# 3x3 convolution of 16 images in bf16, plus a residual

A Trainium2 kernel in Tile, and a series of changes to it. Each change is traced through the code, then its result is given.

The kernel convolves 16 images of 64 channels, held as eight pairs on 128 partitions. ScalarE casts each image from `xr` into a bf16 tile `xp` that keeps odd rows on the lower 64 partitions and even rows on the upper 64, and TensorE runs six weight blocks over four of the eight PSUM banks, giving both output-row parities at once. VectorE adds the result into the residual tile `ro[p]`, which is then stored. Inside one critical section explicit semaphores order everything: `s_x` and `s_r` for loads, `s_pack` for casts, `s_bank` for free PSUM halves, `s_conv` for finished convolutions and `s_add` for adds. The raw weights first occupy the start of `ro[7]` as `wdup`, are transposed on TensorE into `ps[0]`, and `s_wt` holds back the last residual load until they have been read.

## The reference

~~~python
import numpy as np
def setup_inputs():
    batch, c_in, h, w, c_out, k = 16, 64, 64, 64, 64, 3
    return {
        "x": np.random.randn(batch, c_in, h, w).astype(np.float32),
        "weight": np.random.randn(c_out, c_in, k, k).astype(np.float32) * 0.1,
        "residual": np.random.randn(batch, c_out, h, w).astype(np.float32),
    }
def reference(x: np.ndarray, weight: np.ndarray, residual: np.ndarray) -> np.ndarray:
    batch, c_in, h, w = x.shape
    c_out, _, k, _ = weight.shape
    pad = k // 2
    x_pad = np.pad(x, ((0, 0), (0, 0), (pad, pad), (pad, pad)), mode='constant')
    output = np.zeros((batch, c_out, h, w), dtype=np.float32)
    for b in range(batch):
        for co in range(c_out):
            for ci in range(c_in):
                for kh in range(k):
                    for kw in range(k):
                        output[b, co] += weight[co, ci, kh, kw] * x_pad[b, ci, kh:kh+h, kw:kw+w]
    return (output + residual).astype(np.float32)
import numpy as _np_drawn
_drawn = setup_inputs
def setup_inputs():
    _np_drawn.random.seed(180759298)
    return _drawn()
~~~

## The kernel

This version passes the check below.

~~~python
from contextlib import ExitStack
import concourse.bass as bass
import concourse.tile as tile
from concourse import bass_utils, mybir
from concourse._compat import with_exitstack
FP32 = mybir.dt.float32
BF16 = mybir.dt.bfloat16
ADD = mybir.AluOpType.add
PE = mybir.EngineType.PE
@with_exitstack
def kernel_body(
    ctx: ExitStack,
    tc: tile.TileContext,
    x: bass.AP,
    weight: bass.AP,
    residual: bass.AP,
    out: bass.AP,
):
    nc = tc.nc
    B, C, H, W = x.shape
    CO = weight.shape[0]
    K = weight.shape[2]
    assert C == 64 and CO == 64 and K == 3 and H == 64 and W == 64 and B == 16
    NPIX = H * W
    NPAIR = B // 2
    J = H // 2
    JC = 8
    NCHUNK = J // JC
    NXR = 3
    NXP = 4
    NEARLY = 5
    res_bc = residual.rearrange("b c h w -> (b c) (h w)")
    out_bc = out.rearrange("b c h w -> (b c) (h w)")
    x_bc = x.rearrange("b c h w -> (b c) (h w)")
    w_flat = weight.rearrange("co ci kh kw -> co (ci kh kw)")
    pool = ctx.enter_context(tc.tile_pool(name="pool", bufs=1))
    psum = ctx.enter_context(tc.tile_pool(name="psum", bufs=1, space=bass.MemoryType.PSUM))
    ident = pool.tile([64, 64], FP32)
    ro = [pool.tile([128, NPIX], FP32, name=f"ro{p}") for p in range(NPAIR)]
    xr = [pool.tile([128, NPIX], FP32, name=f"xr{i}") for i in range(NXR)]
    xp = [pool.tile([128, J + 1, W], BF16, name=f"xp{i}") for i in range(NXP)]
    wdup = ro[NPAIR - 1][0:64, 0:1152].rearrange("p (d f) -> p d f", d=2)
    wl = pool.tile([128, 2, 3, 2, 64], BF16)
    ps = [psum.tile([128, NCHUNK, JC, W], FP32, name=f"ps{i}") for i in range(2)]
    sem = lambda name: tc.alloc_semaphore(name)
    s_w = sem("s_w")
    s_x = [sem(f"s_x{p}") for p in range(NPAIR)]
    s_r = [sem(f"s_r{p}") for p in range(NPAIR)]
    s_out = sem("s_out")
    s_id = sem("s_id")
    s_wt = sem("s_wt")
    s_pack = sem("s_pack")
    s_bank = sem("s_bank")
    s_conv = sem("s_conv")
    s_add = sem("s_add")
    def load_x(p):
        nc.sync.dma_start(out=xr[p % NXR][:, :], in_=x_bc[128 * p : 128 * p + 128, :]).then_inc(s_x[p], 16)
    def load_ro(p):
        nc.sync.dma_start(out=ro[p][:, :], in_=res_bc[128 * p : 128 * p + 128, :]).then_inc(s_r[p], 16)
    def store(p):
        return nc.sync.dma_start(out=out_bc[128 * p : 128 * p + 128, :], in_=ro[p][:, :])
    def matmul(out_, lhsT, rhs, start, stop, ldweights):
        e = nc.tensor
        if ldweights:
            return e.matmul(out=out_, lhsT=lhsT, rhs=rhs, start=start, stop=stop, skip_group_check=True)
        return e.add_instruction(
            mybir.InstMatmult(
                name=nc.get_next_instruction_name(),
                engine=PE,
                ins=[e.lower_ap(rhs), e.lower_ap(lhsT)],
                outs=[e.lower_ap(out_)],
                start_tensor_calc=start,
                stop_tensor_calc=stop,
                tile_size=(128, 128),
                tile_position=(0, 0),
                bass_skip_group_check=True,
                ldweights=False,
            )
        )
    with tc.tile_critical(no_gpsimd_drain=True):
        for p in range(NPAIR):
            if p >= NXR:
                nc.sync.wait_ge(s_conv, 2 * (p - NXR) + 2)
            load_x(p)
            if p == NPAIR - 1:
                nc.sync.wait_ge(s_wt, 2)
            load_ro(p)
        for p in range(NEARLY):
            nc.sync.wait_ge(s_add, 2 * p + 3)
            store(p).then_inc(s_out, 16)
        nc.gpsimd.memset(ident[:, :], 0.0).then_inc(s_id, 1)
        nc.gpsimd.wait_ge(s_id, 1)
        nc.gpsimd.affine_select(
            out=ident[:, :],
            in_=ident[:, :],
            compare_op=mybir.AluOpType.not_equal,
            fill=1.0,
            base=0,
            pattern=[[-1, 64]],
            channel_multiplier=1,
        ).then_inc(s_id, 1)
        nc.scalar.dma_start(out=wdup[:, 0, :], in_=w_flat[:, :]).then_inc(s_w, 16)
        for n in range(B):
            p, im = divmod(n, 2)
            hp = slice(64 * im, 64 * im + 64)
            x4 = xr[p % NXR].rearrange("q (j two w) -> q j two w", two=2, w=W)
            t = xp[n % NXP]
            if im == 0:
                nc.scalar.wait_ge(s_x[p], 16)
            if n >= NXP:
                nc.scalar.wait_ge(s_conv, n - NXP + 1)
            nc.scalar.copy(out=t[64:128, 0:J, :], in_=x4[hp, :, 0, :])
            nc.scalar.copy(out=t[0:64, 1 : J + 1, :], in_=x4[hp, :, 1, :]).then_inc(s_pack, 1)
        for t in xp:
            nc.vector.memset(t[0:64, 0, :], 0.0)
            nc.vector.memset(t[64:128, J, :], 0.0)
        nc.vector.memset(wl[0:64, 0, :, 1, :], 0.0)
        nc.vector.memset(wl[64:128, 1, :, 0, :], 0.0)
        nc.vector.wait_ge(s_w, 16)
        nc.vector.tensor_copy(out=wdup[:, 1, :], in_=wdup[:, 0, :]).then_inc(s_wt, 1)
        nc.vector.wait_ge(s_wt, 2)
        tpf = ps[0].rearrange("p c j w -> p (c j) w")
        blocks = ((0, 0, 0, 0), (1, 0, 0, 1), (1, 0, 1, 0), (0, 1, 0, 2), (0, 1, 1, 1), (1, 1, 1, 2))
        for half, d, par, kh in blocks:
            hp = slice(64 * half, 64 * half + 64)
            i = nc.vector.tensor_copy(out=wl[hp, d, :, par, :], in_=tpf[hp, 3 * kh : 3 * kh + 3, :])
        i.then_inc(s_bank, 2)
        for n in range(B):
            p, im = divmod(n, 2)
            hp = slice(64 * im, 64 * im + 64)
            o4 = ro[p].rearrange("q (j two w) -> q j two w", two=2, w=W)
            psj = ps[n % 2].rearrange("q c j w -> q (c j) w")
            if im == 0:
                nc.vector.wait_ge(s_r[p], 16)
            nc.vector.wait_ge(s_conv, n + 1)
            for par in range(2):
                i = nc.vector.tensor_tensor(
                    out=o4[hp, :, par, :], in0=psj[64 * par : 64 * par + 64, :, :], in1=o4[hp, :, par, :], op=ADD
                )
                i.then_inc(s_add if par == 0 or n == B - 1 else s_bank, 1)
        nc.tensor.wait_ge(s_id, 2)
        nc.tensor.wait_ge(s_wt, 1)
        wdup3 = wdup.rearrange("p d (ci t) -> p (d ci) t", t=9)
        for t in range(9):
            i = nc.tensor.transpose(out=ps[0][:, t // 8, t % 8, :], in_=wdup3[:, :, t], identity=ident[:, :])
        i.then_inc(s_wt, 1)
        with nc.Fori(0, B // NXP, 1, engines=[PE]):
            for n in range(NXP):
                nc.tensor.wait_ge(s_bank, 1).then_inc(s_bank, -1)
                nc.tensor.wait_ge(s_pack, 1).then_inc(s_pack, -1)
                order = [(1, 0), (1, 1), (0, 0), (0, 1), (2, 0), (2, 1)]
                for i, (kw, d) in enumerate(order):
                    xlo, xhi = max(0, 1 - kw), min(W, W + 1 - kw)
                    for c in range(NCHUNK):
                        j0 = JC * c
                        m = matmul(
                            ps[n % 2][:, c, :, xlo:xhi],
                            wl[:, d, kw, :, :].rearrange("q r c -> q (r c)"),
                            xp[n][:, j0 + d : j0 + d + JC, xlo + kw - 1 : xhi + kw - 1],
                            i == 0,
                            i == len(order) - 1,
                            c == 0,
                        )
                m.then_inc(s_conv, 1)
    for p in range(NEARLY, NPAIR):
        store(p)
    with tc.tile_critical(sync_engine=mybir.EngineType.Pool, no_gpsimd_drain=True):
        nc.gpsimd.wait_ge(s_out, 16 * NEARLY)
_INS = ['x', 'weight', 'residual']
_OUTS = [((16, 64, 64, 64), 'float32')]
def kernel(**inputs):
    import numpy as _np
    import concourse.bacc as _bacc
    import concourse.tile as _tile
    from concourse import mybir as _mybir
    from concourse.bass_utils import run_bass_kernel_spmd as _run
    nc = _bacc.Bacc("TRN2", target_bir_lowering=False, num_devices=1)
    arrays, args = {}, []
    for name in _INS:
        a = _np.ascontiguousarray(inputs[name])
        if a.dtype.kind in "iu":
            a = a.astype(_np.int64)
        arrays[f"in_{name}_dram"] = a
        args.append(nc.dram_tensor(f"in_{name}_dram", a.shape, _mybir.dt.from_np(a.dtype), kind="ExternalInput").ap())
    for i, (shape, dtype) in enumerate(_OUTS):
        dt = _mybir.dt.from_np(_np.dtype(dtype))
        args.append(nc.dram_tensor(f"out_{i}_dram", shape, dt, kind="ExternalOutput").ap())
    with _tile.TileContext(nc) as tc:
        kernel_body(tc, *args)
    r = _run(nc, [arrays], core_ids=[0])
    got = tuple(r.results[0][f"out_{i}_dram"] for i in range(len(_OUTS)))
    return got[0]
~~~

## The check

Each version is built for the chip and then run in the instruction-level simulator with its race detector on. The run must end, and the outputs must be finite and agree with the reference within bounds. A version can fail by a data race (a PSUM bank conflict among them), a semaphore race, a deadlock, NaN or inf, wrong values, a read of memory that it has not written, or a refusal by the build. The simulator fills memory that was never written with NaN and refuses most reads of bytes that still belong to an earlier tile. Tile gives a tile its slot at its first write; tiles of one tag take their slots in the order in which the code first writes them, while other ready work may be reordered; a deadlock over slots is found when the kernel is built.

## Change 1, to the kernel above

~~~diff
--- before.py
+++ after.py
@@ -54,9 +54,9 @@
     s_conv = sem("s_conv")
     s_add = sem("s_add")
     def load_x(p):
-        nc.sync.dma_start(out=xr[p % NXR][:, :], in_=x_bc[128 * p : 128 * p + 128, :]).then_inc(s_x[p], 16)
+        nc.sync.dma_start(out=xr[p % NXR][:, :], in_=x_bc[128 * p : 128 * p + 128, :]).then_inc(s_x[p % NXR], 16)
     def load_ro(p):
-        nc.sync.dma_start(out=ro[p][:, :], in_=res_bc[128 * p : 128 * p + 128, :]).then_inc(s_r[p], 16)
+        nc.sync.dma_start(out=ro[p][:, :], in_=res_bc[128 * p : 128 * p + 128, :]).then_inc(s_r[p % NXR], 16)
     def store(p):
         return nc.sync.dma_start(out=out_bc[128 * p : 128 * p + 128, :], in_=ro[p][:, :])
     def matmul(out_, lhsT, rhs, start, stop, ldweights):
@@ -80,11 +80,13 @@
     with tc.tile_critical(no_gpsimd_drain=True):
         for p in range(NPAIR):
             if p >= NXR:
-                nc.sync.wait_ge(s_conv, 2 * (p - NXR) + 2)
+                nc.sync.wait_ge(s_add, 2 * (p - NXR) + 2)
             load_x(p)
             if p == NPAIR - 1:
                 nc.sync.wait_ge(s_wt, 2)
             load_ro(p)
+            if p == 0:
+                nc.sync.dma_start(out=wdup[:, 0, :], in_=w_flat[:, :]).then_inc(s_w, 16)
         for p in range(NEARLY):
             nc.sync.wait_ge(s_add, 2 * p + 3)
             store(p).then_inc(s_out, 16)
@@ -99,17 +101,16 @@
             pattern=[[-1, 64]],
             channel_multiplier=1,
         ).then_inc(s_id, 1)
-        nc.scalar.dma_start(out=wdup[:, 0, :], in_=w_flat[:, :]).then_inc(s_w, 16)
         for n in range(B):
             p, im = divmod(n, 2)
             hp = slice(64 * im, 64 * im + 64)
             x4 = xr[p % NXR].rearrange("q (j two w) -> q j two w", two=2, w=W)
             t = xp[n % NXP]
             if im == 0:
-                nc.scalar.wait_ge(s_x[p], 16)
+                nc.scalar.wait_ge(s_x[p % NXR], 16 * (p // NXR + 1))
+            i = nc.scalar.copy(out=t[64:128, 0:J, :], in_=x4[hp, :, 0, :])
             if n >= NXP:
-                nc.scalar.wait_ge(s_conv, n - NXP + 1)
-            nc.scalar.copy(out=t[64:128, 0:J, :], in_=x4[hp, :, 0, :])
+                i._wait_ge(s_conv, n - NXP + 1)
             nc.scalar.copy(out=t[0:64, 1 : J + 1, :], in_=x4[hp, :, 1, :]).then_inc(s_pack, 1)
         for t in xp:
             nc.vector.memset(t[0:64, 0, :], 0.0)
@@ -131,12 +132,13 @@
             o4 = ro[p].rearrange("q (j two w) -> q j two w", two=2, w=W)
             psj = ps[n % 2].rearrange("q c j w -> q (c j) w")
             if im == 0:
-                nc.vector.wait_ge(s_r[p], 16)
-            nc.vector.wait_ge(s_conv, n + 1)
+                nc.vector.wait_ge(s_r[p % NXR], 16 * (p // NXR + 1))
             for par in range(2):
                 i = nc.vector.tensor_tensor(
                     out=o4[hp, :, par, :], in0=psj[64 * par : 64 * par + 64, :, :], in1=o4[hp, :, par, :], op=ADD
                 )
+                if par == 0:
+                    i._wait_ge(s_conv, n + 1)
                 i.then_inc(s_add if par == 0 or n == B - 1 else s_bank, 1)
         nc.tensor.wait_ge(s_id, 2)
         nc.tensor.wait_ge(s_wt, 1)
~~~

The change puts the x and residual loads on rotating `s_x` and `s_r` semaphores with cumulative thresholds, gates reloads on `s_add`, issues the weight load from `nc.sync`, and attaches the `s_conv` waits to instructions. Two things are to be checked: whether each load's increments on a reused `s_x` or `s_r` follow a wait on the previous load, and whether the `s_add` gate implies `xr[p % NXR]` was fully read.

`load_x` and `load_ro` increment entry `p % NXR`, so entry 0 takes pairs 0, 3 and 6 and reaches 16, 32 and 48, the values of `16 * (p // NXR + 1)`. From p = 3 on, `nc.sync` first waits for `s_add` at `2 * (p - NXR) + 2`, the parity-0 add of image 2(p-3)+1. VectorE works in order, so its `s_r` wait for pair p-3, made one image earlier, is past.

That add carries `i._wait_ge(s_conv, n + 1)`, so TensorE has finished image 2(p-3)+1 and consumed its `s_pack` increment. The increment sits on ScalarE's second copy, behind the `s_x` wait and the pair's other three copies in a FIFO queue. The slot is therefore read and the old `s_x` wait is past.

The weight load on `nc.sync` is the only source of `s_w`, and `nc.sync.wait_ge(s_wt, 2)` still holds `load_ro(7)` until `wdup` has been read. The largest gate, 10, needs pairs 0 to 4, all issued before it. The second copy and the second add of each image carry no wait, but they stay behind the first in their in-order queues.

Verdict: it passes the check.

Result: the version passed the check.

## Change 2, to the kernel above

~~~diff
--- before.py
+++ after.py
@@ -138,7 +138,7 @@
                     out=o4[hp, :, par, :], in0=psj[64 * par : 64 * par + 64, :, :], in1=o4[hp, :, par, :], op=ADD
                 )
                 i.then_inc(s_add if par == 0 or n == B - 1 else s_bank, 1)
-        nc.tensor.wait_ge(s_id, 2)
+        nc.tensor.wait_ge(s_id, 1)
         nc.tensor.wait_ge(s_wt, 1)
         wdup3 = wdup.rearrange("p d (ci t) -> p (d ci) t", t=9)
         for t in range(9):
~~~

The change lowers the threshold of the TensorE wait on `s_id` ahead of the weight transposes from 2 to 1. Two things are to be checked: whether `s_id` at 1 means that `ident` holds the finished identity matrix, and whether the wait on `s_wt` orders the `affine_select` on `ident` before the transposes that read it.

`s_id` gets two increments, both from Pool. The first is on `nc.gpsimd.memset(ident[:, :], 0.0).then_inc(s_id, 1)`; then comes `nc.gpsimd.wait_ge(s_id, 1)`, and then the `affine_select` that writes `fill=1.0` on the diagonal of `ident` and adds the second. At a count of 1 the tile holds only zeros, and the instruction that writes the ones has just become free to start. `nc.tensor.wait_ge(s_id, 1)` passes at this very point.

The other wait ahead of the transposes is `nc.tensor.wait_ge(s_wt, 1)`. The first increment of `s_wt` is on VectorE's copy into `wdup[:, 1, :]`, which follows VectorE's zero fills and `nc.vector.wait_ge(s_w, 16)`. `s_w` is raised by the weight DMA. Neither VectorE nor that DMA waits for Pool, so this chain says nothing about `affine_select`.

All nine transposes read `identity=ident[:, :]`, and TensorE can start them while Pool is still writing the tile. That is a data race on `ident`.

Verdict: it fails with a data race.

Result: the version failed with a data race.

~~~text
RaceCondition: Single-core race (core 0)
READ(ident_61) without proper synchronization with prior op WRITE(ident_61) which is Pool instruction #7, but this READ is only synchronized with Pool instructions through #5.
Prior Instruction I-116 :  PL TensorScalarAffineSelect out=[dt.float32@ident_61_set:[[64, 64], [1, 64]]] in=[R[Pool_val_1065353216_117], dt.float32@ident_61_set:[[64, 64], [1, 64]]] base=0 pattern=[[-1, 64]] channel_multiplier=1 compare_op=AluOpType.not_equal fill_value=nan  update:S[s_id]++1
Current Instruction I-249 :  PE Matmult wait:S[s_wt]>=1 out=[dt.float32@ps0_78_set:[[2048, 128], [1, 64]]] in=[dt.float32@ident_61_set:[[64, 64], [1, 64]], dt.float32@ro7_69_set:[[4096, 64], [9, 128]]] start_tensor_calc=True stop_tensor_calc=True is_transpose=True tile_size=(64, 128) tile_position=(0, 0) 
~~~

## Change 3, on top of change 1

This one passes the check and is taken as given; some later changes start from it.

~~~diff
--- before.py
+++ after.py
@@ -1,3 +1,4 @@
+import copy
 from contextlib import ExitStack
 import concourse.bass as bass
 import concourse.tile as tile
@@ -44,8 +45,8 @@
     ps = [psum.tile([128, NCHUNK, JC, W], FP32, name=f"ps{i}") for i in range(2)]
     sem = lambda name: tc.alloc_semaphore(name)
     s_w = sem("s_w")
-    s_x = [sem(f"s_x{p}") for p in range(NPAIR)]
-    s_r = [sem(f"s_r{p}") for p in range(NPAIR)]
+    s_x = [sem(f"s_x{i}") for i in range(NXR)]
+    s_r = [sem(f"s_r{i}") for i in range(NXR)]
     s_out = sem("s_out")
     s_id = sem("s_id")
     s_wt = sem("s_wt")
@@ -54,7 +55,7 @@
     s_conv = sem("s_conv")
     s_add = sem("s_add")
     def load_x(p):
-        nc.sync.dma_start(out=xr[p % NXR][:, :], in_=x_bc[128 * p : 128 * p + 128, :]).then_inc(s_x[p % NXR], 16)
+        return nc.sync.dma_start(out=xr[p % NXR][:, :], in_=x_bc[128 * p : 128 * p + 128, :]).then_inc(s_x[p % NXR], 16)
     def load_ro(p):
         nc.sync.dma_start(out=ro[p][:, :], in_=res_bc[128 * p : 128 * p + 128, :]).then_inc(s_r[p % NXR], 16)
     def store(p):
@@ -77,16 +78,31 @@
                 ldweights=False,
             )
         )
+    def to_the_front(dma):
+        def fixed(ap):
+            t = ap.bass_ap.tensor.name
+            return mybir.PhysicalAccessPattern(
+                ap=ap.ap, offset=ap.bass_ap.offset, dtype=ap.dtype, memref=t, memsetref=t + "_set", bass_ap=ap.bass_ap
+            )
+        front = nc.main_func.blocks[0].instructions
+        here = nc.cur_bb.bb.instructions
+        ins = here.pop()
+        assert ins.name == dma.ins.name
+        at = next(
+            i for i, e in enumerate(front) if e.engine == mybir.EngineType.SP and isinstance(e, mybir.InstDrain)
+        )
+        front.insert(at, copy.replace(ins, ins=[fixed(a) for a in ins.ins], outs=[fixed(a) for a in ins.outs]))
     with tc.tile_critical(no_gpsimd_drain=True):
+        nc.sync.dma_start(out=wdup[:, 0, :], in_=w_flat[:, :]).then_inc(s_w, 16)
         for p in range(NPAIR):
             if p >= NXR:
                 nc.sync.wait_ge(s_add, 2 * (p - NXR) + 2)
-            load_x(p)
+            i = load_x(p)
+            if p == 0:
+                to_the_front(i)
             if p == NPAIR - 1:
                 nc.sync.wait_ge(s_wt, 2)
             load_ro(p)
-            if p == 0:
-                nc.sync.dma_start(out=wdup[:, 0, :], in_=w_flat[:, :]).then_inc(s_w, 16)
         for p in range(NEARLY):
             nc.sync.wait_ge(s_add, 2 * p + 3)
             store(p).then_inc(s_out, 16)
~~~

## Change 4, to the kernel above

~~~diff
--- before.py
+++ after.py
@@ -162,10 +162,11 @@
                             c == 0,
                         )
                 m.then_inc(s_conv, 1)
-    for p in range(NEARLY, NPAIR):
+    for p in range(NEARLY, NPAIR - 1):
         store(p)
-    with tc.tile_critical(sync_engine=mybir.EngineType.Pool, no_gpsimd_drain=True):
-        nc.gpsimd.wait_ge(s_out, 16 * NEARLY)
+    with tc.tile_critical(no_gpsimd_drain=True):
+        nc.sync.wait_ge(s_out, 16 * NEARLY)
+    store(NPAIR - 1)
 _INS = ['x', 'weight', 'residual']
 _OUTS = [((16, 64, 64, 64), 'float32')]
 def kernel(**inputs):
~~~

The change moves the closing `s_out` wait from `nc.gpsimd` to `nc.sync` and issues the store of the last pair after that critical section. Two things are to be checked: whether the last three stores are each ordered after the `nc.vector` adds into their `ro[p]`, and whether the `s_out` wait can be satisfied by stores issued before it and holds the kernel's end until they land.

Stores 5 and 6 and `store(NPAIR - 1)` stand outside the critical sections and read `ro[5]`, `ro[6]` and `ro[7]`, pool tiles that the adds of the first critical section write. For such accesses Tile tracks the read after the write and places the semaphore waits itself, so each store starts after the section that holds the adds. A section that touches no tile, placed before the last store, leaves this dependency as it was.

`s_out` is raised by `store(p).then_inc(s_out, 16)` for p from 0 to 4, which makes 5 × 16 = 80, and `16 * NEARLY` is 80. Those stores are issued on `nc.sync` in the first section, behind `s_add` at 3, 5, 7, 9 and 11, while the adds take `s_add` to 17. Nothing behind the closing wait feeds `s_out`, so the wait is met.

`nc.sync` cannot join the kernel's closing barrier before it passes that wait, so the five early stores have landed. The three late ones carry Tile's own completion semaphores.

Verdict: it passes the check.

Result: the version passed the check.

## Change 5, on top of change 3

~~~diff
--- before.py
+++ after.py
@@ -38,9 +38,9 @@
     psum = ctx.enter_context(tc.tile_pool(name="psum", bufs=1, space=bass.MemoryType.PSUM))
     ident = pool.tile([64, 64], FP32)
     ro = [pool.tile([128, NPIX], FP32, name=f"ro{p}") for p in range(NPAIR)]
-    xr = [pool.tile([128, NPIX], FP32, name=f"xr{i}") for i in range(NXR)]
+    xr = [nc.alloc_sbuf_tensor(f"xr{i}", [128, NPIX], FP32) for i in range(NXR)]
     xp = [pool.tile([128, J + 1, W], BF16, name=f"xp{i}") for i in range(NXP)]
-    wdup = ro[NPAIR - 1][0:64, 0:1152].rearrange("p (d f) -> p d f", d=2)
+    wdup = nc.alloc_sbuf_tensor("wdup", [64, 2, 576], FP32)
     wl = pool.tile([128, 2, 3, 2, 64], BF16)
     ps = [psum.tile([128, NCHUNK, JC, W], FP32, name=f"ps{i}") for i in range(2)]
     sem = lambda name: tc.alloc_semaphore(name)
@@ -117,6 +117,7 @@
             pattern=[[-1, 64]],
             channel_multiplier=1,
         ).then_inc(s_id, 1)
+        nc.scalar.dma_start(out=wdup[:, 0, :], in_=w_flat[:, :]).then_inc(s_w, 16)
         for n in range(B):
             p, im = divmod(n, 2)
             hp = slice(64 * im, 64 * im + 64)
~~~

The change allocates `xr` and `wdup` with `nc.alloc_sbuf_tensor` and adds a weight load into `wdup[:, 0, :]` on the `nc.scalar` queue. Two things are to be checked: whether `s_w` at 16 means that no DMA write to `wdup[:, 0, :]` is still in flight, and whether the directly allocated `xr` and `wdup` occupy memory that no pool tile uses.

The version it starts from already issues `nc.sync.dma_start(out=wdup[:, 0, :], in_=w_flat[:, :]).then_inc(s_w, 16)` as the first line of the critical section. The added line issues the same transfer on `nc.scalar`, ahead of ScalarE's image loop. Neither engine waits for anything in the section before its load, so two DMAs write the same 64 rows of 576 floats from two queues at once, and nothing orders one behind the other.

Their increments add up to 32, while the only wait on `s_w` is `nc.vector.wait_ge(s_w, 16)`. Sixteen can be a blend of the two loads, or one load complete with the other still writing while VectorE and TensorE read `wdup`. So the count does not show that writing has ended.

The allocations are not at fault. The pool tiles take 149760 bytes per partition, three `xr` take 49152 and `wdup` 4608, about 199 KiB of the 208 usable, and `load_ro(7)` no longer touches `wdup`. The two writes of `wdup[:, 0, :]` alone make a data race.

Verdict: it fails with a data race.

Result: the version failed with a data race.

~~~text
RaceCondition: Single-core race (core 0)
WRITE(wdup) without proper synchronization with prior op WRITE(wdup) that updates s_w to 16, but this WRITE only waited on s_w >= 0. Both are SDMA packets (numbered per (queue, engine) ring, over the whole run, in the order their producers registered them): prior is packets on HWDGE queue of Activation (qActDynamicHW) engines 0,1,2,3,4,5,6,7,8,9,10,11,12,13,14,15 (#0 on engine 0); current is packets on HWDGE queue of SP (qSPDynamicHW) engines 0,1,2,3,4,5,6,7,8,9,10,11,12,13,14,15 (#1 on engine 0): different DMA queues, and nothing but a waited semaphore orders packets across queues. Remedy: wa [cut]
[cut]
~~~

## Change 6, on top of change 1

~~~diff
--- before.py
+++ after.py
@@ -44,8 +44,8 @@
     ps = [psum.tile([128, NCHUNK, JC, W], FP32, name=f"ps{i}") for i in range(2)]
     sem = lambda name: tc.alloc_semaphore(name)
     s_w = sem("s_w")
-    s_x = [sem(f"s_x{p}") for p in range(NPAIR)]
-    s_r = [sem(f"s_r{p}") for p in range(NPAIR)]
+    s_x = [sem(f"s_x{i}") for i in range(NXR)]
+    s_r = [sem(f"s_r{i}") for i in range(NXR)]
     s_out = sem("s_out")
     s_id = sem("s_id")
     s_wt = sem("s_wt")
@@ -80,7 +80,7 @@
     with tc.tile_critical(no_gpsimd_drain=True):
         for p in range(NPAIR):
             if p >= NXR:
-                nc.sync.wait_ge(s_add, 2 * (p - NXR) + 2)
+                nc.sync.wait_ge(s_conv, 2 * (p - NXR) + 2)
             load_x(p)
             if p == NPAIR - 1:
                 nc.sync.wait_ge(s_wt, 2)
~~~

The change allocates NXR semaphores each for `s_x` and `s_r` and gates the reloads on `s_conv` where `s_add` was used. Two things are to be checked: whether the `s_conv` gate implies that the copies out of `xr[p % NXR]` have finished, and whether it implies that `nc.vector` has waited for the previous load on `s_r[p % NXR]` before `load_ro(p)` increments it again.

For p of 3 or more the gate is `s_conv` at `2 * (p - NXR) + 2`, when TensorE has finished both images of pair p-3. Each consumed an `s_pack` increment from ScalarE's second copy, which follows the `s_x` wait. The slot is read and that wait is past.

For `s_r`, `load_ro(3)` adds to `s_r[0]`. VectorE has by then passed `nc.vector.wait_ge(s_w, 16)`, and the weights were issued behind `load_ro(0)` over the same 16 engines. The Trainium skill, "DMA: Bandwidth & Descriptors", has a completion increment land after every earlier write of its engine, so `s_r[0]` stood at 16 already.

`load_ro(1)` was issued after the weights and lacks that cover. `load_ro(4)` adds to `s_r[1]` once `s_conv` is 4. Images 2 and 3 need the third and fourth `s_bank` credits, from the second adds of images 0 and 1. VectorE's wait for `s_r[1]` at 16 comes after those, so it may be pending when the count moves towards 32, and either load can meet it: a semaphore race.

Verdict: it fails with a semaphore race.

Result: the version failed with a semaphore race.

~~~text
SemaphoreRace: SP (I-94) increments semaphore 105:s_r1 from 16 to 32 and is not ordered after DVE (I-184)'s wait for it >= 16, which can be met by SP (I-86) (incremented it to 16) and also by this update: on hardware the wait may pass after either.
~~~

## Change 7, on top of change 3

~~~diff
--- before.py
+++ after.py
@@ -38,9 +38,9 @@
     psum = ctx.enter_context(tc.tile_pool(name="psum", bufs=1, space=bass.MemoryType.PSUM))
     ident = pool.tile([64, 64], FP32)
     ro = [pool.tile([128, NPIX], FP32, name=f"ro{p}") for p in range(NPAIR)]
-    xr = [pool.tile([128, NPIX], FP32, name=f"xr{i}") for i in range(NXR)]
+    xr = [nc.alloc_sbuf_tensor(f"xr{i}", [128, NPIX], FP32) for i in range(NXR)]
     xp = [pool.tile([128, J + 1, W], BF16, name=f"xp{i}") for i in range(NXP)]
-    wdup = ro[NPAIR - 1][0:64, 0:1152].rearrange("p (d f) -> p d f", d=2)
+    wdup = nc.alloc_sbuf_tensor("wdup", [64, 2, 576], FP32)
     wl = pool.tile([128, 2, 3, 2, 64], BF16)
     ps = [psum.tile([128, NCHUNK, JC, W], FP32, name=f"ps{i}") for i in range(2)]
     sem = lambda name: tc.alloc_semaphore(name)
~~~

The change allocates `xr` and `wdup` with `nc.alloc_sbuf_tensor`, so `wdup` is no longer a view of `ro[NPAIR - 1]`. Two things are to be checked: whether the new allocations fit beside the pool tiles without sharing bytes, and whether the kernel's explicit semaphores alone order every access to `xr` and `wdup`, including the first x load moved by `to_the_front`.

Per partition the pool tiles take 256 bytes for `ident`, 8 × 16384 for `ro`, 4 × 4224 for `xp` and 1536 for `wl`, together 149760. The direct tensors add 3 × 16384 for `xr` and 2 × 576 × 4 = 4608 for `wdup`. The sum is 203520 bytes, about 199 KiB of the 208 KiB usable, so each gets bytes of its own.

`xr` is written by `load_x` and read by ScalarE's copies. Every pair's first copy follows `nc.scalar.wait_ge(s_x[p % NXR], 16 * (p // NXR + 1))`. The load at the front is the first write of `xr[0]`, has no earlier reader, and still raises `s_x[0]`. A reload waits for `s_add` at `2 * (p - NXR) + 2`; that add waited on `s_conv`, which needed the pair's `s_pack` increments.

`wdup` is written by one DMA, then by VectorE's copy after `s_w` at 16, and read by TensorE after `s_wt` at 1. No later instruction overwrites it, because `load_ro(7)` now fills other bytes. The explicit semaphores cover all accesses.

Verdict: it passes the check.

Result: the version passed the check.
